# A change to a kernel

A Trainium2 kernel in raw Bass. Each change is traced through the code before it is run; then its result is given, and at the end why.

## The inputs

From the reference program:

~~~python
D_MODEL = 1024
BATCH = 1
SEQ = 512
DEPTH = 1
MIX_WIDTH = D_MODEL
A_HEADS = 4
A_DV = MIX_WIDTH // 2 // A_HEADS
A_DK = A_DV // 2
B_HEADS = 4
B_DV = MIX_WIDTH // 2 // B_HEADS
B_DK = B_DV // 2
A_QK = A_HEADS * A_DK
A_V = A_HEADS * A_DV
B_QK = B_HEADS * B_DK
B_V = B_HEADS * B_DV
GLA_RANK = 16
GLA_GATE_TEMP = 16.0
CONV_W = 3
D_FF = 2816
CHUNK = 64
EPS = 1e-6
IN_WIDTHS = (2 * A_QK, A_V, A_V, 4 * A_HEADS, B_QK, B_QK, B_V, B_V, 2 * GLA_RANK)
IN_COLS = 2 * A_QK + A_V + A_V + 4 * A_HEADS + B_QK + B_QK + B_V + B_V + 2 * GLA_RANK
DEPTH_2 = 2
N_EVEN = (DEPTH_2 + 1) // 2
N_ODD = DEPTH_2 // 2
MEM_LEN = 256
XA_HEADS = 4
XA_HEAD_DIM = D_MODEL // XA_HEADS
POOL_W = D_MODEL // 2
POOL_WINDOWS = (2, 4, 8, 16)
N_POOL_GROUPS = len(POOL_WINDOWS)
POOL_GROUP = POOL_W // N_POOL_GROUPS
CONV_W_2 = D_MODEL // 2
CONV_K = 31
MLA_HEADS = 16
QK_NOPE = 64
QK_ROPE = 32
V_HEAD = 64
Q_LORA = 384
KV_LORA = 256
ROPE_THETA = 10000.0
Q_BLOCK = 128
FFN_CONV_K = 3
NEG = -1e30
def setup_inputs(seed=0):
    out = dict(first_inputs(seed))
    for name, value in second_inputs(seed + 1).items():
        if name != "x":
            out[name + "_2"] = value
    return out
def setup_inputs(seed=0):
    import zlib
    import numpy as np
    out = dict(_drawn_inputs(seed))
    spreads = {}
    factors = {'mlstm_conv_b': 3.42,
     'gla_b': 8.0,
     'ffn_conv_b': 4.706,
     'norm_mix_g_2': 8.0,
     'norm_xa_g_2': 8.0,
     'norm_mem_g_2': 8.0,
     'norm_ffn_g_2': 8.0,
     'ffn_conv_b_2': 8.0,
     'pool_scale_2': 8.0,
     'conv_dw_b_2': 22.59,
     'conv_ln_g_2': 21.65,
     'conv_ln_b_2': 30.372,
     'mla_q_norm_g_2': 8.0,
     'mla_kv_norm_g_2': 8.0,
     'final_norm_g_2': 8.419}
    for name, (base, spread) in spreads.items():
        noise = np.random.default_rng([zlib.crc32(name.encode()), seed]).standard_normal(out[name].shape)
        drawn = base * np.exp(spread * noise) if base else spread * noise
        out[name] = __import__('jax').numpy.asarray(drawn.astype(out[name].dtype))
    for name, factor in factors.items():
        out[name] = (out[name] * factor).astype(out[name].dtype)
    return out
~~~

## The kernel

This version passes the check below. Parts that the changes do not touch are left out, as marked.

~~~python
import numpy as np
import concourse.bass as bass
from concourse import mybir
from contextlib import ExitStack
F32 = mybir.dt.float32
F32R = mybir.dt.float32r
I32 = mybir.dt.int32
ALU = mybir.AluOpType
ACT = mybir.ActivationFunctionType
AX = mybir.AxisListType
P = 128
S = 512
D = 1024
KD = D // P
NB = S // P
MEM = 256
# ... lines 17 to 22 stand in the diff
HALVES = (1, 2, 4, 8, 16, 32, 64)
POOL_WINDOWS = (2, 4, 8, 16)
CONV_K = 31
SUM_TAPS = {2: (1, 0), 3: (0, 0), 6: (1, 1), 9: (2, 0), 10: (3, 0), 12: (2, 1), 13: (3, 1), 15: (2, 2), 17: (3, 2),
            20: (3, 3)}
# ... lines 28 to 58 left out
for _i in range(3):
# ... lines 60 to 67 left out
    for _t, _c in enumerate(THIRDS):
# ... lines 69 to 74 left out
SEQ = []
# ... lines 76 to 95 left out
POS = {_key: _i for _i, _key in enumerate(SEQ)}
# ... lines 97 to 100 left out
TILES = [("lr_gates", 1), ("a_qk", (0,)), ("row_sum1", 1), ("col_sum1", 1), ("a_qk", (1,)), ("gate_cols", 1),
# ... lines 102 to 126 left out
for _i in range(3):
# ... lines 128 to 137 left out
    if _i == 2:
# ... lines 139 to 142 left out
        for _n in range(MLA_HEADS + 2):
            if _n < MLA_HEADS:
                TILES += [("score", range(3 * _n, 3 * _n + 3))]
            TILES += [("mla_v", {0: (4, 5), 1: (6,), 2: (7,)}.get(_n, ()))]
            if _n >= 3 and _n % 2:
                TILES += [("value", ((_n - 3) // 2,))]
            if 1 <= _n <= MLA_HEADS:
                TILES += [("turn", range(3 * _n - 3, 3 * _n))]
        TILES += [("mla_o", 8)]
# ... lines 152 to 155 left out
    if _i > 0:
        TILES += [(f"row_sum_x{_i - 1}", 1), (f"xq{_i - 1}", 8), (f"xatt{_i - 1}", 24), (f"xo{_i - 1}", 8)]
    TILES += [(f"row_sum_f{_i}", 1)]
    for _t, _c in enumerate(THIRDS):
        TILES += [(f"ff{_i}_gu{_t}", 2 * _c)]
# ... lines 161 to 168 stand in the diff
    if _n not in TILE0:
        TILE0[_n] = _at
        _at += sum(len(_c) for _m, _c in TILES if _m == _n)
BANK, TURN, TILE_DONE = [0] * _at, [0] * _at, [None] * _at
_next, _uses, _others = 0, [0] * 8, 0
_count = {n: k for n, k, _ in UNITS}
for _n, _i in [(_n, _i) for _n, _c in TILES for _i in _c]:
    _t = TILE0[_n] + _i
    BANK[_t] = OWN_BANKS[_n][_i] if _n in OWN_BANKS else _next % 8
    _next = BANK[_t] + 1
    TURN[_t] = _uses[BANK[_t]]
    _uses[BANK[_t]] += 1
    if _n == "pc_out":
        TILE_DONE[_t] = ("unit", POS["pc_out", 3 + _i // 2 if _i < 6 else _i] + 1)
    elif _n in ("b_v", "q_pe") and _i < 3 or _n == "mla_v" and 4 <= _i < 7 or _n == "k_nope" and _i % 4 < 3 \
# ... lines 184 to 208 left out
POSTS = {"post0": ("w_out", (("norm_b", 2), ("w_out", 6))), "post1": ("ff0_d2", (("ff0_d2", 2), ("ff0_d2", 5)))}
# ... lines 210 to 212 left out
def program(nc, x_t, mem_t, positions, weights, pool_w, gla_w2, vecs, consts, masks, out):
    ctx = ExitStack()
    with ctx:
# ... lines 216 to 224 left out
        XT = at("XT", [P, KD, S])
# ... lines 226 to 229 left out
        actH = at("actH", [P, KD, S], F32R)
        actL = at("actL", [P, KD, S], F32R)
        mix_at = place[0]
        MIX = at("MIX", [P, KD, S])
        place[0] += 768
        raw = at("raw", [P, RING, UNIT])
        wH = at("wH", [P, RING, UNIT], F32R)
        wL = at("wL", [P, RING, UNIT], F32R)
# ... lines 238 to 243 left out
        rstd = at("rstd", [P, S])
        rcol = at("rcol", [P, NB])
        ssq = at("ssq", [P, S])
        sq = at("sq", [P, 2, S])
        lnb = at("lnb", [P, S])
# ... lines 249 to 358 left out
        def v(name, i=0):
            return VT[:, VEC[name] + i:VEC[name] + i + 1]
        def c(name, w=P):
            return CT[:, CONST[name]:CONST[name] + w]
        ident, ones, past, future = c("ident"), c("ones"), c("past"), c("future")
        upto, since, twice, neg_future = c("upto"), c("since"), c("twice"), c("neg_future")
        bank = [ctx.enter_context(nc.psum_tensor(f"bank{i}", [P, S], F32)) for i in range(8)]
        loaded = [sem(f"loaded{i}") for i in range(RING)]
        hi_split = sem("hi_split")
        split = sem("split")
        unit_done = sem("unit_done")
        tile_done = sem("tile_done")
# ... lines 371 to 377 left out
        rstd_ready = sem("rstd_ready")
        v_step, a_step = sem("v_step"), sem("a_step")
        out_done = sem("out_done")
        named = {}
        def sig(name):
# ... lines 383 to 388 stand in the diff
        def gone_wait(eng, n):
            eng.wait_ge(evacuated[BANK[n]], TURN[n] + 1)
        def free(ins, n):
            ins.then_inc(evacuated[BANK[n]], 1)
        def psum(n):
            return bank[BANK[n]]
        def walk(t, rows, first, dims):
            a = t[rows, 0, 0:1]
            return bass.AP(a.tensor, a.offset + first, [list(a.ap[0])] + [d for d in dims if d[1] > 1])
# ... lines 398 to 401 left out
        def seam_tile(norm, c_):
            return TILE0[SEAMS[norm]] + c_
        def seam_count(norm, c_):
            return KD * list(SEAMS).index(norm) + c_ + 1
# ... lines 406 to 432 left out
        def _(sp):
            def load(u, slot, w):
                sp.dma_start(raw[:, slot, 0:w], weights[u, :, 0:w]).then_inc(loaded[slot], 16)
            def exchange():
                for i in range(4):
                    gone_wait(sp, TILE0["a_qk"] + i)
# ... lines 439 to 442 left out
            def row_max(i):
                h, d = i // 2, i % 2
                if i == 1:
                    sp.wait_ge(sig("rows_ready"), 1)
                if i > 3:
                    sp.wait_ge(sig("max_used"), i - 3)
# ... lines 449 to 451 left out
            for u0, n, w, kind, ahead in runs:
# ... lines 453 to 455 left out
                while i0 < n and (u0 + i0 < RING or (n - i0) % RING or u0 + i0 <= POS["b_r", 0]):
                    for i in ahead_of.get(u0 + i0, ()):
                        row_max(i)
                    if u0 + i0 >= RING:
                        sp.wait_ge(split, u0 + i0 - RING + 1)
                    if u0 + i0 < 3:
                        for c_ in ((0,), (1,), range(2, KD))[u0 + i0]:
                            sp.dma_start(XT[:, c_, :], x_t[c_ * P:c_ * P + P, :]).then_inc(x_in[c_], 16)
                    load(u0 + i0 + ahead, (u0 + i0) % RING, w)
                    if u0 + i0 == 2:
                        sp.dma_start(CT[:, :], consts).then_inc(tables_in, 16)
                        sp.dma_start(W2[:, :, :], gla_w2).then_inc(tables_in, 16)
                    if u0 + i0 == RING - 1:
                        sp.dma_start(MASK[:, :, :], masks).then_inc(sig("level_masks"), 16)
                    i0 += 1
                if i0 < n:
                    with sp.Fori(0, (n - i0) // RING) as i:
                        for j in range(RING):
# ... lines 474 to 480 stand in the diff
            pool.wait_ge(sig("zero_set"), 1)
            nothing = zero[:, 0:1]
            skipped, taken = [0], [0]
            def split_lead():
                pool.wait_ge(loaded[0], 16)
                src = raw[:, 0, 0:8 * 48].rearrange("p (k c) -> p k c", k=KD)
                hi, lo = (t[:, 0, 0:8 * 48].rearrange("p (k c) -> p k c", k=KD) for t in (wH, wL))
                parts = ((slice(0, 32), slice(16, 48)), (slice(32, 48), slice(0, 16)))
                for to, at_ in parts:
                    ins = nc.gpsimd.tensor_tensor(hi[:, :, to], src[:, :, at_],
                                                  nothing.unsqueeze(1).broadcast_to([P, KD, at_.stop - at_.start]), ALU.add)
                ins.then_inc(hi_split, 1)
                pool.wait_ge(hi_split, 1)
                for to, at_ in parts:
                    ins = nc.gpsimd.tensor_tensor(lo[:, :, to], src[:, :, at_], hi[:, :, to].bitcast(F32), ALU.subtract)
                ins.then_inc(split, 1)
            def split_unit(u, slot, turn, w):
# ... lines 498 to 501 left out
                nc.gpsimd.tensor_tensor(wL[:, slot, 0:w], raw[:, slot, 0:w], wH[:, slot, 0:w].bitcast(F32),
                                        ALU.subtract).then_inc(split, 1)
# ... lines 504 to 526 left out
            for u0, n, w, kind, _ in runs:
# ... lines 528 to 534 left out
                if u0 == POS["a_o", 0]:
                    for j in range(n):
                        slot = (u0 + j) % RING
                        pool.wait_ge(sig("memory_hi"), j + 1)
                        nc.gpsimd.tensor_tensor(wL[:, slot, 0:w], raw[:, slot, 0:w], wH[:, slot, 0:w].bitcast(F32),
                                                ALU.subtract).then_inc(split, 1)
# ... lines 541 to 545 left out
                if kind == "memory":
                    with pool.Fori(0, n // RING) as i:
                        for j in range(RING):
                            slot = (u0 + j) % RING
                            pool.wait_ge(sig("memory_hi"), i * RING + (taken[0] + j + 1))
                            nc.gpsimd.tensor_tensor(wL[:, slot, 0:w], raw[:, slot, 0:w],
                                                    wH[:, slot, 0:w].bitcast(F32), ALU.subtract).then_inc(split, 1)
                    skipped[0] += n
                    taken[0] += n
                    continue
                while i0 < n and (u0 + i0 < RING or (n - i0) % RING):
                    u = u0 + i0
                    if u >= RING:
                        pool.wait_ge(unit_done, u - RING + 1)
# ... lines 560 to 562 left out
                        split_unit(u, u % RING, u // RING, w)
                    i0 += 1
                if i0 < n:
                    with pool.Fori(0, (n - i0) // RING) as i:
                        for j in range(RING):
# ... lines 568 to 573 stand in the diff
            def claim(n):
                if TURN[n] > 0:
                    pe.wait_ge(evacuated[BANK[n]], TURN[n])
            def three(out_, aH, aL, bH, bL, first, last):
                mm(out_, aH, bH, start=first, stop=False)
                mm(out_, aH, bL, start=False, stop=False)
                return mm(out_, aL, bH, start=False, stop=last)
            def wait_hn(norm, k):
                pe.wait_ge(hn_ready, KD * NORM[norm] + k + 1)
            def project(name, bH, bL, kd=KD, cols=S, ready=None, after={}, lead=0, order=None, late=0):
                order = range(COUNT[name]) if order is None else order
                def part(i, k):
                    u, n = POS[name, i], TILE0[name] + i
                    if k == 0:
                        pe.wait_ge(split, u + 1)
                        claim(n)
                    cut = slice(k * P, k * P + P)
                    last = three(psum(n)[:, 0:cols], wH[:, u % RING, cut], wL[:, u % RING, cut],
                                 bH[:, k, :], bL[:, k, :], k == 0, k == kd - 1)
                    if k == kd - 1:
                        last.then_inc(unit_done, 1)
# ... lines 595 to 607 left out
            def project_natural(name, aH, aL, kd, blocks, tile0, u0, units, after={}):
                for i in range(units):
                    u = u0 + i
                    pe.wait_ge(split, u + 1)
                    ks = [k for k in (2 * i, 2 * i + 1) if k < kd]
                    for b in range(blocks):
# ... lines 614 to 617 left out
                        for k in ks:
                            cut = slice((k - 2 * i) * S, (k - 2 * i) * S + S)
                            last = three(psum(n)[:, :], aH[:, k, tok], aL[:, k, tok], wH[:, u % RING, cut],
                                         wL[:, u % RING, cut], k == 0, k == kd - 1)
                    last.then_inc(unit_done, 1)
                    if i in after:
                        after[i]()
            def row_sums(n, norm, cols=S):
                if norm in SEAMS:
                    gone_wait(pe, seam_tile(norm, KD - 1))
                else:
                    pe.wait_ge(sq_used, SQ_END[norm])
                claim(n)
                mm(psum(n)[:, 0:cols], ones, ssq[:, 0:cols], start=True, stop=True).then_inc(tile_done, 1)
            def col_sums(n, norm, blocks=NB):
                pe.wait_ge(sq_used, SQ_END[norm])
                claim(n)
                for b in range(blocks):
                    last = mm(psum(n)[:, b:b + 1], ssq[:, b * P:b * P + P], ones[:, 0:1], start=True, stop=True)
                last.then_inc(tile_done, 1)
            def memory_key(i):
                u, n = POS["mem_k0", i], key_tile(i)
                if i == 0:
                    wait_hn("mem0", KD - 1)
                pe.wait_ge(split, u + 1)
                if i > 3 or i % 2 == 0:
                    claim(n)
                to = psum(n)[:, MEM:2 * MEM] if i in (1, 3) else psum(n)[:, 0:MEM]
                for k in range(KD):
                    cut = slice(k * P, k * P + P)
# ... lines 648 to 653 stand in the diff
                        project(f"ff{f}_gu0", hnH, hnL, ready=lambda k: wait_hn(norm, k), lead=3 if f == 0 else 2,
# ... lines 655 to 660 stand in the diff
            def lead_in(k):
                u, n = POS["lr_gates", 0], TILE0["lr_gates"]
                if k == 0:
                    pe.wait_ge(split, u + 1)
                    claim(n)
                cut = slice(k * 48, k * 48 + 48)
                last = three(psum(n)[0:48, :], wH[:, u % RING, cut], wL[:, u % RING, cut], hnH[:, k, :], hnL[:, k, :],
                             k == 0, k == KD - 1)
                if k == KD - 1:
                    last.then_inc(unit_done, 1)
            def key_query(i, k):
                u, n = POS["a_qk", i], TILE0["a_qk"] + i
                if k == 0:
                    pe.wait_ge(split, u + 1)
                    claim(n)
                cut = slice(k * P, k * P + P)
                last = three(psum(n)[:, :], wH[:, u % RING, cut], wL[:, u % RING, cut], hnH[:, k, :], hnL[:, k, :],
                             k == 0, k == KD - 1)
                if k == KD - 1:
                    last.then_inc(unit_done, 1)
# ... lines 681 to 684 left out
            def gate_columns():
# ... lines 686 to 691 left out
                last.then_inc(tile_done, 1)
            def cumulate():
# ... lines 694 to 703 left out
                last.then_inc(tile_done, 1)
            def gate_rows():
                gone_wait(pe, TILE0["cum"])
                for i, src in enumerate((aN, bN)):
# ... lines 708 to 711 left out
                    last.then_inc(tile_done, 1)
# ... lines 713 to 729 left out
            def score_tiles(h):
# ... lines 731 to 733 left out
                for j in range(0, NB, 2):
# ... lines 735 to 737 left out
                    mm(psum(n)[:, :], qkA[rows, 2 + h // 2, j * P:j * P + P], qkA[rows, h // 2, :], start=True,
                       stop=True).then_inc(tile_done, 1)
# ... lines 740 to 759 left out
            def value_block(b):
# ... lines 761 to 763 left out
                for k in range(KD):
                    u = POS["b_v", k // 2]
                    pe.wait_ge(split, u + 1)
                    cut = slice(k % 2 * S, k % 2 * S + S)
# ... lines 768 to 805 left out
            def gate_half(name, i, half):
# ... lines 807 to 810 left out
                for k in range(4 * half, 4 * half + 4):
                    cut = slice(k * P, k * P + P)
# ... lines 813 to 982 left out
            def out_pairs(pairs, half, ks):
                for k in ks:
# ... lines 985 to 988 left out
                    for i in pairs:
# ... lines 990 to 992 left out
                        for q in range(2):
# ... lines 994 to 996 left out
                            cut = slice((4 * q + k) * P, (4 * q + k) * P + P)
# ... lines 998 to 1009 left out
            for m in (6, 7):
# ... lines 1011 to 1013 left out
                for k in range(KD):
                    cut = slice(k * P, k * P + P)
# ... lines 1016 to 1020 left out
            def latent(i, ks):
                u, n = POS["w_dq", i], TILE0["w_dq"] + i
                for k in ks:
# ... lines 1024 to 1026 left out
                    cut = slice(k * P, k * P + P)
# ... lines 1028 to 1031 left out
            def key_position(k):
# ... lines 1033 to 1036 left out
                cut = slice(k * 32, k * 32 + 32)
# ... lines 1038 to 1076 left out
            def contents(name, i, per, kd, c0):
                u = POS[name, i]
                pe.wait_ge(split, u + 1)
                for q in range(per):
                    n = TILE0[name] + per * i + q
                    claim(n)
                    for k in range(kd):
                        cut = slice((q * kd + k) * P, (q * kd + k) * P + P)
# ... lines 1085 to 1093 left out
            for b in range(NB):
                n, tok = TILE0["q_pe"] + b, slice(b * P, b * P + P)
                claim(n)
                for k in range(3):
                    u = POS["q_pe", k // 2]
                    pe.wait_ge(split, u + 1)
                    cut = slice(k % 2 * S, k % 2 * S + S)
                    last = three(psum(n)[:, :], cH[:, k, tok], cL[:, k, tok], wH[:, u % RING, cut],
                                 wL[:, u % RING, cut], k == 0, k == 2)
                    if b == NB - 1 and k > 0:
                        last.then_inc(unit_done, 1)
                if b < NB - 1:
                    last.then_inc(tile_done, 1)
# ... lines 1107 to 1118 left out
            def later_value(b):
                u, n = POS["mla_v", 1], TILE0["mla_v"] + 4 + b
                pe.wait_ge(split, u + 1)
                claim(n)
                tok = slice(b * P, b * P + P)
                for k in range(2):
                    cut = slice(k * S, k * S + S)
                    last = three(psum(n)[:, :], cH[:, 3 + k, tok], cL[:, 3 + k, tok], wH[:, u % RING, cut],
                                 wL[:, u % RING, cut], k == 0, k == 1)
                last.then_inc(unit_done if b == NB - 1 else tile_done, 1)
            def att_scores(h):
# ... lines 1130 to 1132 left out
                for t, b, c0, o in SCORE_AT:
# ... lines 1134 to 1139 left out
                    if o != 1:
                        last.then_inc(tile_done, 1)
            def att_turn(h):
                for t in range(3):
                    claim(TILE0["turn"] + 3 * h + t)
                for _, b, _, o in SCORE_AT:
                    pe.wait_ge(sig("m_probs"), 4 * h + o + 1)
                    for j in range(b + 1):
# ... lines 1148 to 1151 left out
                        if (b, j) in ((2, 2), (1, 0), (1, 1)):
                            last.then_inc(tile_done, 1)
            def att_values(pair):
# ... lines 1155 to 1160 left out
                for j in range(NB):
                    for i in range(2):
                        h = 2 * pair + i
                        last = mm(psum(n)[64 * i:64 * i + 64, j * P:], VL[:, j, h * 64:h * 64 + 64],
                                  PX2[:, h % 4, ROWS_AT[j]:ROWS_AT[j] + S - j * P], start=(j == 0), stop=(j == NB - 1))
                last.then_inc(tile_done, 1)
# ... lines 1167 to 1172 left out
                    att_values((i - 3) // 2)
                if 1 <= i <= MLA_HEADS:
                    att_turn(i - 1)
            oH_, oL_ = (oHL[:, :, :].rearrange("p (a two) s -> p a two s", two=2)[:, :, i, :] for i in range(2))
# ... lines 1177 to 1183 stand in the diff
            run = nc.scalar.activation
            def link(ins):
                step[0] += 1
                ins.then_inc(a_step, 1)
                act.wait_ge(a_step, step[0])
            def square(src, cols=S, dst=None):
                if dst is None:
                    if nsq[0] >= 2:
                        act.wait_ge(sq_used, nsq[0] - 1)
                    dst = sq[:, nsq[0] % 2, 0:cols]
                run(dst, src, ACT.Square).then_inc(sq_ready, 1)
                nsq[0] += 1
            def high(dst, src, gain):
                run(dst, src, ACT.Copy, scale=gain).then_inc(hi_ready, 1)
            def head_square(h):
                gone_wait(act, TILE0[f"o{h // 2}"] + h % 2)
                run(sq[:, h % 2, :], YB[:, h, :], ACT.Square).then_inc(sig("head_sq"), 1)
            def norm_chunk(norm, c_):
                act.wait_ge(sig("x_added"), seam_count(norm, c_))
                if norm != "final":
                    high(hnH[:, c_, :], XT[:, c_, :], v(norm, c_))
                run(psum(seam_tile(norm, c_))[:, :], XT[:, c_, :], ACT.Square).then_inc(sig("seam_sq"), 1)
            def inverse_root(n, dst, tmp, width, cols=S, signal=None, rows=P):
# ... lines 1207 to 1210 left out
                run(dst, tmp, ACT.Exp, scale=-0.5).then_inc(signal, 1)
            def row_root(n, width=D):
                inverse_root(n, rstd[:, :], lnb[:, :], width, signal=rstd_ready)
            def memory_high(i):
                u = MEMORY[i]
                act.wait_ge(loaded[u % RING], 16 * (u // RING + 1))
                act.wait_ge(unit_done, u - RING + 1)
                run(wH[:, u % RING, :], raw[:, u % RING, :], ACT.Copy).then_inc(sig("memory_hi"), 1)
# ... lines 1219 to 1222 left out
            def feed_forward(f):
                base = TILE0[f"row_sum_f{f}"]
                row_root(base)
                for t, chunks in enumerate(THIRDS):
                    for j in range(chunks):
                        q = sum(THIRDS[:t]) + j
                        i, s_ = f * NF + q, q % 2
# ... lines 1230 to 1233 left out
                        run(psum(n)[:, :], gpad[:, s_, mid:mid + S], ACT.Identity, bias=v(f"fconv_b{f}", q),
                            scale=v(f"fconv_w{f}", 3 * q + 1)).then_inc(sig("conv_mid"), 1)
                        act.wait_ge(sig("conv_done"), g + 1)
                        free(run(cva[:, s_, :], psum(n)[:, :], ACT.Gelu_apprx_tanh if f == 0 else ACT.Silu), n)
                        if j == 0 and t > 0:
                            act.wait_ge(unit_done, LAST[f"ff{f}_d{t - 1}"])
                        act.wait_ge(sig("hval_ready"), i + 1)
                        run(actH[:, j, :], psum(n + 1)[:, :], ACT.Copy).then_inc(sig("hid_hi"), 1)
# ... lines 1242 to 1256 left out
            for c_ in range(KD):
# ... lines 1258 to 1261 left out
                run(bank[3 + c_ % 2][:, :], XT[:, c_, :], ACT.Copy).then_inc(sig("x_copied"), 1)
# ... lines 1263 to 1266 left out
            def conv_middle(i):
                act.wait_ge(sig("qk_in"), i + 1)
                run(psum(TILE0["a_qk"] + i)[:, :], cpad[:, i % 2, 2:2 + S], ACT.Identity, bias=v("mconv_b", i),
                    scale=v("mconv_w", 3 * i + 1)).then_inc(sig("conv_mid"), 1)
# ... lines 1271 to 1290 left out
            free(run(guardC[:, :, :, :], psum(n)[:, 0:64].rearrange("p (d b h) -> p d b h", d=2, b=NB), ACT.Exp,
                     scale=-1.0), n)
            def first_values():
                act.wait_ge(sig("rcol_ready"), 1)
                for b in range(NB):
                    n = TILE0["a_v"] + b
                    tile_wait(act, n)
                    free(run(VA[:, b, :, 0:P], psum(n)[:, :].rearrange("p (h e) -> p h e", h=4), ACT.Copy,
                             scale=rcol[:, b:b + 1]), n)
# ... lines 1300 to 1450 left out
            def post_norm(post, next_norm):
                n, first = TILE0[post], KD * list(POSTS).index(post)
# ... lines 1453 to 1579 left out
            def cross_attention(l, next_norm):
# ... lines 1581 to 1595 left out
                for h in range(4):
                    for pair in range(2):
# ... lines 1598 to 1601 left out
                        for q in range(2):
                            last = run(EX[:, pair, q, :], psum(n)[:, q * MEM:q * MEM + MEM], ACT.Exp,
                                       bias=xst[:, pair, 2 + q:3 + q], scale=1.0 / 16,
# ... lines 1605 to 1689 left out
            def att_probs(h):
                for t, b, c0, o in SCORE_AT:
# ... lines 1692 to 1695 left out
                    last = run(EM[:, h % 2, b, 0:w], psum(n)[:, c0 * P:c0 * P + w], ACT.Exp,
                               bias=mst[:, h % 2, o:o + 1], scale=-1.0, accum_out=mst[:, h % 2, 4 + o:5 + o])
# ... lines 1698 to 1721 left out
                    if i >= 5:
                        tile_wait(act, TILE0["value"] + (i - 5) // 2)
                    att_rows(i - 1)
            for c_ in range(KD):
# ... lines 1726 to 1737 stand in the diff
            tt, ts, stt = nc.vector.tensor_tensor, nc.vector.tensor_scalar, nc.vector.scalar_tensor_tensor
            def link(ins):
                step[0] += 1
                ins.then_inc(v_step, 1)
                dve.wait_ge(v_step, step[0])
            def add_squares(first, cols=S, src=None):
                dve.wait_ge(sq_ready, nsq[0] + 1)
                s_ = sq[:, nsq[0] % 2, 0:cols] if src is None else src
                if first:
                    ins = nc.vector.tensor_copy(ssq[:, 0:cols], s_)
                else:
                    ins = tt(ssq[:, 0:cols], ssq[:, 0:cols], s_, ALU.add)
# ... lines 1750 to 1752 left out
            def low(dst, src, gain, hi):
                dve.wait_ge(hi_ready, nhn[0] + 1)
                stt(dst, src, gain, hi.bitcast(F32), ALU.mult, ALU.subtract).then_inc(hn_ready, 1)
                nhn[0] += 1
            def norm_chunk(norm, c_):
                n = seam_tile(norm, c_)
                if norm != "final":
                    low(hnL[:, c_, :], XT[:, c_, :], v(norm, c_), hnH[:, c_, :])
                dve.wait_ge(sig("seam_sq"), seam_count(norm, c_))
                if c_ == 0:
                    free(nc.vector.tensor_copy(ssq[:, :], psum(n)[:, :]), n)
                else:
                    free(tt(ssq[:, :], psum(n)[:, :], ssq[:, :], ALU.add), n)
                gone_wait(dve, n)
            def root_wait():
                nroot[0] += 1
                dve.wait_ge(rstd_ready, nroot[0])
            def scaled(dst, n, rows=slice(0, P)):
                tile_wait(dve, n)
                free(tt(dst, psum(n)[rows, :], rstd[rows, :], ALU.mult), n)
            def convolve(pad, acc, left, right, w, q):
                nconv[0] += 1
                dve.wait_ge(sig("conv_mid"), nconv[0])
                link(stt(acc, pad[:, left:left + S], v(w, 3 * q), acc, ALU.mult, ALU.add))
                stt(acc, pad[:, right:right + S], v(w, 3 * q + 2), acc, ALU.mult, ALU.add).then_inc(sig("conv_done"), 1)
            def memory_norm():
                dve.wait_ge(mem_in, 48)
                for c_ in range(KD):
                    add_squares(c_ == 0, MEM)
                dve.wait_ge(sig("mem_root"), 1)
                for c_ in range(KD):
# ... lines 1784 to 1789 stand in the diff
                for s_ in range(2):
                    nc.vector.memset(gpad[:, s_, 0:2], 0.0)
                    link(nc.vector.memset(gpad[:, s_, 2 + S:4 + S], 0.0))
                for t, chunks in enumerate(THIRDS):
                    for j in range(chunks):
                        q = sum(THIRDS[:t]) + j
                        i, s_ = f * NF + q, q % 2
                        n = TILE0[f"ff{f}_gu{t}"] + 2 * j
                        tile_wait(dve, n)
                        tt(gpad[:, s_, 2:2 + S], psum(n)[:, :], rstd[:, :], ALU.mult).then_inc(sig("gate_in"), 1)
                        tile_wait(dve, n + 1)
                        tt(psum(n + 1)[:, :], psum(n + 1)[:, :], rstd[:, :], ALU.mult)
                        convolve(gpad[:, s_, :], psum(n)[:, :], left, right, f"fconv_w{f}", q)
                        gone_wait(dve, n)
                        tt(psum(n + 1)[:, :], psum(n + 1)[:, :], cva[:, s_, :], ALU.mult).then_inc(sig("hval_ready"), 1)
# ... lines 1805 to 1810 stand in the diff
                            if m == 0:
                                memory_norm()
                            continue
                        tile_wait(dve, n)
                        if f == 0 and t == 1:
                            gone_wait(dve, TILE0["ff0_d0"] + m)
                        if f == 0 and t == 2:
                            tt(psum(n)[:, :], psum(n)[:, :], acc[:, m, :], ALU.add).then_inc(sig("post_sum"), 1)
                            if m > 0:
                                post_squares("ff0_d2", m - 1)
                            continue
                        if t == 2:
                            tt(acc[:, m, :], psum(n)[:, :], acc[:, m, :], ALU.add).then_inc(sig("x_added"), 1)
                        else:
                            free(tt(acc[:, m, :], psum(n)[:, :], acc[:, m, :], ALU.add), n)
# ... lines 1826 to 1844 left out
            def post_norm(post, gain, next_norm):
                first = KD * list(POSTS).index(post)
                root = psum(TILE0[post])[:, :]
                root_wait()
                for name, m in POSTS[post][1]:
                    gone_wait(dve, TILE0[name] + m)
                def new_low(c_):
                    dve.wait_ge(sig("x_copied_back"), first + c_ + 1)
# ... lines 1853 to 1857 left out
                for c_ in range(KD):
                    fresh = fresh_bank(post, c_)
                    if c_ < KD - 1:
                        dve.wait_ge(sig("post_copied"), (KD - 1) * (first // KD) + c_ + 1)
# ... lines 1862 to 1865 left out
                    tt(fresh, MIX[:, c_, :], root, ALU.mult).then_inc(sig("post_scaled"), 1)
                    dve.wait_ge(sig("post_scaled"), first + c_ + 1)
                    stt(fresh, fresh, v(gain, c_), XT[:, c_, :], ALU.mult, ALU.add).then_inc(sig("x_new"), 1)
# ... lines 1869 to 1933 left out
            def weights(i):
# ... lines 1935 to 1939 left out
                for j in range(NB):
                    n = TILE0[f"s{h}"] + j
                    tile_wait(dve, n)
                    cols = slice(j * P, S) if d == 0 else slice(0, j * P + P)
# ... lines 1944 to 2281 left out
            def rotate(dst, n, temp, cos, sin, signal):
# ... lines 2283 to 2291 left out
                tt(dst, to, ssq[:, 0:heads * 32].rearrange("p (h c) -> p h c", c=32), ALU.add).then_inc(signal, 1)
# ... lines 2293 to 2325 left out
            scale = (64 + 32) ** -0.5
# ... lines 2327 to 2341 left out
            def att_inverse(h):
                for t, cols in enumerate((slice(0, 1), slice(1, 3), slice(3, 4))):
                    gone_wait(dve, TILE0["score"] + 3 * h + t)
                    nc.vector.reciprocal(mst[:, h % 2, 8 + cols.start:8 + cols.stop],
                                         mst[:, h % 2, 4 + cols.start:4 + cols.stop]).then_inc(sig("m_inverse"), 1)
# ... lines 2347 to 2355 left out
                    att_low((i - 3) // 2)
                if 1 <= i <= MLA_HEADS:
                    if i >= 5:
                        tile_wait(dve, TILE0["value"] + (i - 5) // 2)
                    att_rows(i - 1)
# ... lines 2361 to 2370 stand in the diff
    k, n = w.shape
    return w.reshape(k // P, P, n // P, P).transpose(2, 1, 0, 3).reshape(n // P, P, k)
def moving(w):
    k, n = w.shape
    units = []
    for g in range(n // S):
        chunks = [w[c * P:c * P + P, g * S:g * S + S] for c in range(k // P)]
        for i in range(0, len(chunks), 2):
            units.append(np.concatenate(chunks[i:i + 2], axis=1))
    return units
def lay_weights(a):
    w_in = a["w_in"][0]
    widths = (512, 512, 512, 16, 256, 256, 512, 512, 32)
    a_qk, a_v, a_o, gates, b_q, b_k, b_v, b_r, b_lr = np.split(w_in, np.cumsum(widths)[:-1], axis=1)
# ... lines 2385 to 2429 left out
def lay_vectors(a):
    cols = {
# ... lines 2432 to 2494 left out
~~~

## The check

Each version is built for the chip and then run in the instruction-level simulator with its race detector on. The run must end, and the outputs must be finite and agree with the reference within bounds. A version can fail by a data race, a semaphore race, a deadlock, NaN or inf, wrong values, a read of memory that it has not written, or a refusal by the build. The simulator fills memory that was never written with NaN and refuses most reads of bytes that still belong to an earlier tile.

## Change 1, to the kernel above

~~~diff
--- before.py
+++ after.py
@@ -17,6 +17,8 @@
 FF = 2816
 NF = FF // P
 THIRDS = (8, 8, 6)
+WHOLE = 5
+ENDS = (slice(0, 256), slice(256, 512))
 RING = 4
 UNIT = 1024
 BIG = 1e30
@@ -161,8 +163,8 @@
         if (_i, _t) == (0, 0):
             TILES += [("ff0_d0", range(4)), ("mem_sums", 1), ("ff0_d0", range(4, 8))]
         else:
-            TILES += [(f"ff{_i}_d{_t}", 8)]
-TILES += [("row_sum_end", 1)]
+            TILES += [(f"ff{_i}_d{_t}", 8 if (_i, _t) != (2, 2) else WHOLE)]
+TILES += [("end0", 3), ("end1", (0,)), ("row_sum_end", (0,)), ("end1", (1, 2)), ("row_sum_end", (1,))]
 TILES = [(_n, range(_c) if isinstance(_c, int) else _c) for _n, _c in TILES]
 TILE0, _at = {}, 0
 for _n, _ in TILES:
@@ -383,6 +385,8 @@
             if name not in named:
                 named[name] = sem(name)
             return named[name]
+        def end_tile(s_, m):
+            return TILE0[f"end{s_}"] + m - WHOLE
         def tile_wait(eng, n):
             kind, count = TILE_DONE[n]
             eng.wait_ge(unit_done if kind == "unit" else tile_done, count)
@@ -474,7 +478,16 @@
                             u = u0 + i0 + j
                             sp.wait_ge(split, i * RING + (u - RING + 1))
                             load(i * RING + (u + ahead), u % RING, w)
-            sp.wait_ge(out_done, 16 * KD)
+            for c_ in range(KD):
+                sp.wait_ge(sig("end_early"), c_ + 1)
+                sp.dma_start(out[c_ * P:c_ * P + P, ENDS[0]], MIX[:, c_, ENDS[0]]).then_inc(out_done, 16)
+            for c_ in (0, 1):
+                sp.wait_ge(sig("end_shared"), c_ + 1)
+                sp.dma_start(out[c_ * P:c_ * P + P, ENDS[1]], MIX[:, c_, ENDS[1]]).then_inc(out_done, 16)
+            for c_ in (3, 5, 7):
+                sp.wait_ge(sig("end_late"), c_ - 1)
+                sp.dma_start(out[c_ * P:c_ * P + P, ENDS[1]], MIX[:, c_, ENDS[1]]).then_inc(out_done, 16)
+            sp.wait_ge(out_done, 16 * 2 * KD)
         @block.gpsimd
         def _(pool):
             nc.gpsimd.memset(zero[:, :], 0.0).then_inc(sig("zero_set"), 1)
@@ -568,6 +581,15 @@
                             u = u0 + i0 + j
                             pool.wait_ge(unit_done, i * RING + (u - RING + 1))
                             split_unit(i * RING + u, u % RING, i + u // RING, w)
+            for c_ in (0, 1):
+                pool.wait_ge(sig("x_added"), seam_count("final", c_))
+                nc.gpsimd.tensor_tensor(MIX[:, c_, ENDS[1]], XT[:, c_, ENDS[1]], v("final", c_).broadcast_to([P, 256]),
+                                        ALU.mult).then_inc(sig("end_gain"), 1)
+            pool.wait_ge(sig("end_root_copy"), 1)
+            for c_ in (0, 1):
+                pool.wait_ge(sig("end_gain"), c_ + 1)
+                nc.gpsimd.tensor_tensor(MIX[:, c_, ENDS[1]], MIX[:, c_, ENDS[1]], rstd[:, ENDS[1]], ALU.mult)\
+                    .then_inc(sig("end_shared"), 1)
         @block.tensor
         def _(pe):
             mm = nc.tensor.matmul
@@ -648,6 +670,43 @@
                     last = three(to, wH[:, u % RING, cut], wL[:, u % RING, cut], memH[0][:, k, :], memL[0][:, k, :],
                                  k == 0, k == KD - 1)
                 last.then_inc(unit_done, 1)
+            def last_down(chunks):
+                def part(i, k, cols):
+                    u, n = POS["ff2_d2", i], TILE0["ff2_d2"] + i
+                    if cols in ENDS:
+                        n = end_tile(ENDS.index(cols), i)
+                    if k == 0:
+                        pe.wait_ge(split, u + 1)
+                        claim(n)
+                    cut = slice(k * P, k * P + P)
+                    last = three(psum(n)[:, cols], wH[:, u % RING, cut], wL[:, u % RING, cut],
+                                 actH[:, k, cols], actL[:, k, cols], k == 0, k == chunks - 1)
+                    if k == chunks - 1:
+                        last.then_inc(tile_done if cols in ENDS else unit_done, 1)
+                def half_sums(s_):
+                    n = TILE0["row_sum_end"] + s_
+                    pe.wait_ge(sig("end_sum"), s_ + 1)
+                    claim(n)
+                    first = mm(psum(n)[:, 0:256], ones, ssq[:, ENDS[s_]], start=True, stop=s_ == 0)
+                    if s_ == 0:
+                        first.then_inc(tile_done, 1)
+                    else:
+                        pe.wait_ge(sig("end_square"), 1)
+                        mm(psum(n)[:, 0:256], ones, sq[:, 0, 0:256], start=False, stop=True).then_inc(tile_done, 1)
+                for k in range(chunks):
+                    gone_wait(pe, TILE0["ff2_gu2"] + 2 * k + 1)
+                    for i in range(2):
+                        part(i, k, slice(0, S))
+                for i in range(2, WHOLE):
+                    for k in range(chunks):
+                        part(i, k, slice(0, S))
+                for s_ in range(2):
+                    for i in range(WHOLE, KD):
+                        for k in range(chunks):
+                            part(i, k, ENDS[s_])
+                        if (s_, i) == (1, WHOLE):
+                            half_sums(0)
+                half_sums(1)
             def feed_forward(f, norm):
                 for t, chunks in enumerate(THIRDS):
                     if t == 0:
@@ -655,6 +714,9 @@
                                 after={3 if f == 0 else 1: lambda: row_sums(TILE0[f"row_sum_f{f}"], norm)})
                     else:
                         project(f"ff{f}_gu{t}", hnH, hnL)
+                    if (f, t) == (2, 2):
+                        last_down(chunks)
+                        continue
                     project(f"ff{f}_d{t}", actH, actL, kd=chunks, lead=2,
                             after={3: lambda: row_sums(TILE0["mem_sums"], "mem", MEM)} if (f, t) == (0, 0) else {},
                             ready=lambda k: gone_wait(pe, TILE0[f"ff{f}_gu{t}"] + 2 * k + 1))
@@ -1177,7 +1239,6 @@
             project("mla_o", oH_, oL_, ready=lambda k: gone_wait(pe, TILE0["value"] + k), lead=2)
             cross_attention(1)
             feed_forward(2, "ffn2_1")
-            row_sums(TILE0["row_sum_end"], "final")
         @block.scalar
         def _(act):
             step, nsq = [0], [0]
@@ -1726,12 +1787,33 @@
                 norm_chunk("xa1", c_)
             cross_attention(1, "ffn2_1")
             feed_forward(2)
-            for c_ in range(KD):
+            for c_ in range(WHOLE):
                 norm_chunk("final", c_)
-            row_root(TILE0["row_sum_end"])
-            for c_ in range(KD):
-                act.wait_ge(sig("final"), c_ + 1)
-                act.dma_start(out[c_ * P:c_ * P + P, :], MIX[:, c_, :]).then_inc(out_done, 16)
+            ends = TILE0["row_sum_end"]
+            def end_square(s_, m):
+                act.wait_ge(sig("x_added"), seam_count("final", m) + (KD - WHOLE) * s_)
+                if (s_, m) == (1, KD - 1):
+                    run(sq[:, 0, 0:256], XT[:, m, ENDS[s_]], ACT.Square).then_inc(sig("end_square"), 1)
+                else:
+                    run(psum(end_tile(s_, m))[:, ENDS[s_]], XT[:, m, ENDS[s_]], ACT.Square)\
+                        .then_inc(sig("seam_sq"), 1)
+            def end_log(s_):
+                tile_wait(act, ends + s_)
+                link(run(lnb[:, ENDS[s_]], psum(ends + s_)[:, 0:256], ACT.Ln, bias=v("eps"), scale=1.0 / D))
+            for m in range(WHOLE, KD):
+                end_square(0, m)
+            nc.scalar.preload_act_table_set("natural_log_exp_and_others")
+            end_square(1, WHOLE)
+            end_log(0)
+            run(rstd[:, ENDS[0]], lnb[:, ENDS[0]], ACT.Exp, scale=-0.5).then_inc(sig("end_root"), 1)
+            for m in range(WHOLE + 1, KD):
+                end_square(1, m)
+            end_log(1)
+            run(psum(ends + 1)[:, ENDS[1]], lnb[:, ENDS[1]], ACT.Exp, scale=-0.5).then_inc(sig("end_root"), 1)
+            run(rstd[:, ENDS[1]], lnb[:, ENDS[1]], ACT.Exp, scale=-0.5).then_inc(sig("end_root_copy"), 1)
+            for c_ in (2, 4, 6):
+                act.wait_ge(sig("end_late"), c_ - 1)
+                act.dma_start(out[c_ * P:c_ * P + P, ENDS[1]], MIX[:, c_, ENDS[1]]).then_inc(out_done, 16)
         @block.vector
         def _(dve):
             step, nsq, nhn, nroot, nconv, posts = [0], [0], [0], [0], [0], [0]
@@ -1784,6 +1866,47 @@
                     tt(memT[:, c_, :], memT[:, c_, :], rmem[:, :], ALU.mult).then_inc(sig("mem_normed"), 1)
             def memory_low(l, c_):
                 low(memL[l][:, c_, :], memT[:, c_, :], v(f"mem{l}", c_), memH[l][:, c_, :])
+            def ending():
+                for m in range(WHOLE):
+                    n = TILE0["ff2_d2"] + m
+                    tile_wait(dve, n)
+                    tt(XT[:, m, :], psum(n)[:, :], XT[:, m, :], ALU.add).then_inc(sig("x_added"), 1)
+                    if m > 0:
+                        norm_chunk("final", m - 1)
+                norm_chunk("final", WHOLE - 1)
+                def add_half(s_, m):
+                    n = end_tile(s_, m)
+                    tile_wait(dve, n)
+                    tt(XT[:, m, ENDS[s_]], psum(n)[:, ENDS[s_]], XT[:, m, ENDS[s_]], ALU.add).then_inc(sig("x_added"), 1)
+                def sum_half(s_, m):
+                    n = end_tile(s_, m)
+                    dve.wait_ge(sig("seam_sq"), seam_count("final", m) + (KD - WHOLE) * s_)
+                    last = tt(ssq[:, ENDS[s_]], psum(n)[:, ENDS[s_]], ssq[:, ENDS[s_]], ALU.add)
+                    if m == KD - 1 - s_:
+                        last.then_inc(sig("end_sum"), 1)
+                    else:
+                        link(last)
+                def scale(c_):
+                    stt(MIX[:, c_, ENDS[0]], XT[:, c_, ENDS[0]], v("final", c_), rstd[:, ENDS[0]], ALU.mult, ALU.mult)\
+                        .then_inc(sig("end_early"), 1)
+                for m in range(WHOLE, KD):
+                    add_half(0, m)
+                    sum_half(0, m)
+                add_half(1, WHOLE)
+                sum_half(1, WHOLE)
+                dve.wait_ge(sig("end_root"), 1)
+                for c_ in range(5):
+                    scale(c_)
+                add_half(1, KD - 2)
+                sum_half(1, KD - 2)
+                scale(5)
+                add_half(1, KD - 1)
+                scale(6)
+                scale(7)
+                dve.wait_ge(sig("end_root"), 2)
+                for c_ in range(2, KD):
+                    stt(MIX[:, c_, ENDS[1]], XT[:, c_, ENDS[1]], v("final", c_), psum(TILE0["row_sum_end"] + 1)[:, ENDS[1]],
+                        ALU.mult, ALU.mult).then_inc(sig("end_late"), 1)
             def feed_forward(f, next_norm):
                 root_wait()
                 left, right = (1, 3) if f == 0 else (0, 2)
@@ -1805,6 +1928,9 @@
                         dve.wait_ge(sig("hid_hi"), i + 1)
                         free(tt(actL[:, j, :], psum(n + 1)[:, :], actH[:, j, :].bitcast(F32), ALU.subtract), n + 1)
                     acc = MIX if f == 0 else XT
+                    if (f, t) == (2, 2):
+                        ending()
+                        return
                     for m in range(KD):
                         n = TILE0[f"ff{f}_d{t}"] + m
                         if f == 0 and t == 0:
@@ -2361,10 +2487,6 @@
             add_to_x("mla_o", "xa1")
             cross_attention(1, "ffn2_1")
             feed_forward(2, "final")
-            root_wait()
-            for c_ in range(KD):
-                stt(MIX[:, c_, :], XT[:, c_, :], v("final", c_), rstd[:, :], ALU.mult, ALU.mult)\
-                    .then_inc(sig("final"), 1)
 def columns(a):
     return a.reshape(-1, P).T
 def stationary(w):
~~~

### Trace

1. Hunks in order.
- Constants `WHOLE = 5` and `ENDS`, two column halves of 256.
- `TILES`: `ff2_d2` shrinks from 8 tiles to 5; `end0` (3), `end1` (3) and `row_sum_end` (2) are added in an interleaved order.
- `end_tile(s_, m)` gives `TILE0[f"end{s_}"] + m - 5`.
- SP: 8 early, 2 shared and 3 late output DMAs, then a wait for 16·2·KD on `out_done`.
- Pool: gain, then root, on `MIX` chunks 0 and 1, columns 256:512.
- PE: `last_down` replaces the last `project`; the final `row_sums` is removed.
- ACT: half squares, two logs, three exponentials, 3 DMAs.
- DVE: `ending` replaces the last add loop and the final scaling.

2. Banks. The `ff2_d2` tiles take banks b..b+4 (mod 8), and `end0` takes b+5..b+7. Then `end1[0]` takes b, `row_sum_end[0]` b+1, `end1[1]` b+2, `end1[2]` b+3, `row_sum_end[1]` b+4. This holds provided none of these names is in `OWN_BANKS`, whose lines are left out. The 12 tiles of `ff2_gu2` before them end at b+7, so `end0` follows gu2 tiles 9, 10 and 11. PE has `gone_wait` on every odd gu2 tile; even tiles are covered by `claim`. The second-lap tiles claim banks of `ff2_d2[0..4]`, each freed by DVE in `norm_chunk("final", 0..4)`. Five frees meet five claims.

3. Does `tile_done` count in PE's order? The list order is end0 ×3, end1[0], rse[0], end1[1], end1[2], rse[1]. PE runs s_=0: i=5,6,7; then s_=1, i=5, `half_sums(0)`, i=6, i=7, `half_sums(1)`. Each group increments `tile_done` once, in the same order. In `half_sums(1)` only the second matmul increments.

4. Units 5 to 7 of `ff2_d2` no longer increment `unit_done`. Who waits for them? A split of unit u waits for `unit_done` at `u - RING + 1`. If `ff2_d2` ends `SEQ` (its lines are left out), its unit 7 needs only unit 3, which is a whole part and increments. During the halves units 4..7 occupy the four slots, so 5, 6 and 7 stay resident for both passes; nothing overwrites them. The `TILE_DONE` rule for ordinary names is left out; the passing `ff2_d2` mapped one tile to one unit, and tiles 0..4 keep their indices.

5. PE arithmetic. For i=0,1 the loop is over k first, so the two groups are open together, but in different banks; `start=k==0` clears bits only in the bank written. For a half, all 6 k steps go to one bank and one column range. `cols in ENDS` compares slices by value: slice(0,512) is in neither. In `half_sums(1)` the first matmul starts and the second accumulates on the same 256 columns, with no other start in that bank between. The second is ones times the square of chunk 7, exactly the term that `sum_half` omits.

6. `x_added`, with base B: whole chunks give B+1..B+5, first halves B+6..B+8, second halves B+9..B+11. ACT waits `seam_count + 3·s_`: (0,5) B+6, (0,7) B+8, (1,5) B+9, (1,6) B+10, (1,7) B+11. `seam_sq` follows: (1,5) B+9 and (1,6) B+10; (1,7) uses `end_square`. DVE waits the same numbers. The counts need "final" to be the last seam; `seam_count` takes positions, and no later norm exists in the printed program.

7. Deadlock, walked through DVE, ACT and PE. DVE runs `add_half(0,m)`, then waits for ACT's square; ACT's three squares wait only on `x_added`. `sum_half(0,7)` raises `end_sum` to 1. PE has by then issued end1[0] before stopping in `half_sums(0)`. DVE then does (1,5), which needs end1[0] only. ACT squares it before `end_log(0)`, so DVE gets past `sum_half(1,5)` and waits for `end_root` 1; ACT needs rse[0], which PE supplies.
Next, DVE scales 0..4, adds (1,6), and waits for its square; ACT is in that loop. `sum_half(1,6)` gives `end_sum` 2. `add_half(1,7)` gives B+11, ACT raises `end_square`, PE finishes rse[1], and ACT exponentiates. No cycle forms.

8. DVE read-after-write on `ssq`: the Trainium skill's VectorE page warns that consecutive instructions are not safe without a semaphore. `norm_chunk` ends with `gone_wait(dve, n)`. Then (0,5) and (0,6) are linked, (0,7) signals PE; (1,5) is linked before (1,6). Does the write of `ssq[:, ENDS[1]]` collide with PE reading `ENDS[0]`? The columns are disjoint. `XT` written by `add_half(1,7)` is read at the end after `end_root` 2, which passes through x_added, ACT, PE and ACT. For first halves, `end_root` 1 carries the same chain.

9. PSUM sharing. ACT squares into an end bank after `x_added`, when DVE's read has completed; DVE reads it after `seam_sq`. These banks are not touched by PE again. On rse[1], ACT reads columns 0:256 under `link`, writes columns 256:512, and DVE reads after `end_root` 2. The third Exp writes `rstd`, not that bank, so no two engines meet in a bank. Each DVE instruction has at most one PSUM tensor input, and the PSUM page allows that; all writes are fp32.

10. Overwrites of `rstd`, `lnb`, `sq`. The last reads of `rstd` in the feed-forward are on DVE before `ending`; ACT's first write follows rse[0], hence `end_sum`. `lnb` was read by the earlier Exp, whose `rstd_ready` DVE waited for. `sq[:,0]` was last used before this feed-forward, and ACT's write follows x_added. The `rstd` halves are disjoint: DVE reads 0:256 while ACT writes 256:512.

11. Pool. It reads `XT` chunks 0 and 1 after `x_added`; later adds touch chunks 5..7 only. `v("final", c_).broadcast_to([P, 256])` gives matching shapes, all operands in SBUF, so GpSimd's lack of PSUM access is respected: that is why `rstd[:, ENDS[1]]` is written besides the PSUM copy. The in-place second multiply waits `end_gain` and `end_root_copy`. Does an earlier user of `MIX` bytes remain? f=0 uses `MIX` beside `gpad`, `cva`, `actH`, so the feed-forward buffers are separate; aliases at `mix_at` are in lines left out, and users before this phase lie behind the `x_added` chain.

12. Outputs. Half 0: 8 DMAs after `end_early` c+1. Half 1: chunks 0,1 after `end_shared`; 3,5,7 after `end_late` 2,4,6; ACT's 2,4,6 after 1,3,5. DVE increments `end_late` for c=2..7 as 1..6. Total 16 DMAs × 16 = 256 = 16·2·8. The only wait on `out_done` is for that full sum, so no partial value can meet it.

13. ACT tables. The skill's activation page lists exp and ln in `natural_log_exp_and_others`. It names relu, copy, identity and abs as filler in every set, without listing Square there; it also says a load is placed before activations that need one. Whether the preload call has other rules is not shown. Eight new semaphore names replace one; the total is not printed.

14. Weighing: no count, bank or order disagreed. The riskiest new access is DVE's read of `psum(TILE0["row_sum_end"] + 1)[:, ENDS[1]]`, closed by `dve.wait_ge(sig("end_root"), 2)`. Residual doubt lies in the unseen `TILE_DONE` rule and the preload. The forecast is that the version passes.

Verdict before the run: it passes the check (chance of passing: 86 in 100).

### Result

The version passed the check. It also gave the right result on a Trainium2 chip.

## Why change 1 passed

A near version failed with a data race:

~~~text
PsumBankConflict: PSUM bank conflict (core 0): PE WRITE(bank3) and the earlier Activation WRITE(bank3) both use PSUM bank 3, partitions 0-31, and nothing orders them: the earlier instruction is Activation instruction #978 and engine PE is only synchronized with Activation instructions through #972.
Prior Instruction I-13938 : ACT Activation wait:S[x_added]>=46 out=[dt.float32@bank3_set:[[512, 128], [1, 256]]] in=[dt.float32@XT_49_set+2560:[[4096, 128], [1, 256]], 0, 1, 0] func=ActivationFunctionType.Square  update:S[seam_sq]++1
[cut]
~~~

From that version to this one (the hunks that bear on the fault; 2 others are left out):

~~~diff
--- before.py
+++ after.py
@@ -164,6 +164,6 @@
             TILES += [("ff0_d0", range(4)), ("mem_sums", 1), ("ff0_d0", range(4, 8))]
         else:
-            TILES += [(f"ff{_i}_d{_t}", 8)]
-TILES += [("row_sum_end", 2)]
+            TILES += [(f"ff{_i}_d{_t}", 8 if (_i, _t) != (2, 2) else WHOLE)]
+TILES += [("end0", 3), ("end1", (0,)), ("row_sum_end", (0,)), ("end1", (1, 2)), ("row_sum_end", (1,))]
 TILES = [(_n, range(_c) if isinstance(_c, int) else _c) for _n, _c in TILES]
 TILE0, _at = {}, 0
@@ -386,4 +386,6 @@
                 named[name] = sem(name)
             return named[name]
+        def end_tile(s_, m):
+            return TILE0[f"end{s_}"] + m - WHOLE
         def tile_wait(eng, n):
             kind, count = TILE_DONE[n]
@@ -672,5 +674,7 @@
                 def part(i, k, cols):
                     u, n = POS["ff2_d2", i], TILE0["ff2_d2"] + i
-                    if k == 0 and cols.start == 0:
+                    if cols in ENDS:
+                        n = end_tile(ENDS.index(cols), i)
+                    if k == 0:
                         pe.wait_ge(split, u + 1)
                         claim(n)
@@ -1795,5 +1796,5 @@
                     run(sq[:, 0, 0:256], XT[:, m, ENDS[s_]], ACT.Square).then_inc(sig("end_square"), 1)
                 else:
-                    run(psum(seam_tile("final", m))[:, ENDS[s_]], XT[:, m, ENDS[s_]], ACT.Square)\
+                    run(psum(end_tile(s_, m))[:, ENDS[s_]], XT[:, m, ENDS[s_]], ACT.Square)\
                         .then_inc(sig("seam_sq"), 1)
             def end_log(s_):
~~~

The easiest place to break is the overlap of the two halves of chunks 5 to 7. While PE multiplies a later half, ACT writes the square of an earlier half into PSUM with `run(psum(end_tile(s_, m))[:, ENDS[s_]]`. The deciding rule comes from the PSUM page and agrees with the message: ordering goes by bank and quadrant, so disjoint columns do not help.

In the near version both halves of a chunk lay in one `ff2_d2` tile, and PE claimed only under `if k == 0 and cols.start == 0:`. The message names ACT #978, a Square waiting for `x_added` 46, with XT offset 2560 = 5·512, so chunk 5, first half, written to bank 3. The PE write is not identified by instruction; likely it is the second half of chunk 5. PE was ordered only through ACT #972.

Here `n = end_tile(ENDS.index(cols), i)` gives each half its own tile. The interleaved `TILES` entries put `end0` on the three banks after `ff2_d2`, and `end1` on the banks of `ff2_d2` 0, 2 and 3. PE claims each of these tiles; the `ff2_d2` banks are freed in `norm_chunk`, after DVE has waited for ACT's square, and the `end0` banks when the last `ff2_gu2` tiles are evacuated. No later PE tile takes a bank that holds a half's square.

The trace in hindsight. The forecast was right, and no step's conclusion is false. One clause of step 11 is too narrow: after chunk 1's `x_added` the later adds touch chunks 2 to 4 as well as 5 to 7, but none touches chunk 0 or 1 again. Step 9 decided it: ACT squares into an end bank after `x_added`, and "These banks are not touched by PE again". Step 2 supplies the banks: b+5 to b+7 for `end0`, then b, b+2 and b+3 for `end1`, with five claims met by five frees. Step 14 named the read of `row_sum_end` as riskiest, whereas the near version broke on the chunk halves. Steps 2, 4 and 11 rested on left-out lines (`OWN_BANKS`, the end of `SEQ`, aliases of `MIX`), and step 14 on the unseen `TILE_DONE` rule. The pass settles these and step 13's doubts about the preload and the semaphore total for this build; the correct chip run also answers for the preload there.

To carry over. When a matmul output is split into column halves so that another engine can work on one while PE writes the other, check that the halves lie in different PSUM banks and that every reused bank is claimed after that engine's last access.
